# A change to a kernel

A Trainium2 kernel in Tile for eight cores. Each change is traced through the code before it is run; then its result is given, and at the end why.

## The inputs

From the reference program:

~~~python
D_MODEL = 1024
BATCH = 1
SEQ = 256
DEPTH = 2
GRID_W = 64
CTX_LEN = 256
ROPE_BASE = 10000.0
ROPE_DIM = 64
ROPE_FREQS = ROPE_DIM // 4
NORM_EPS = 1e-6
MASK_VALUE = -1e30
DIFF_HEADS = 4
DIFF_DIM = 64
DIFF_VDIM = 2 * DIFF_DIM
DIFF_QBLOCK = 128
HGRN_HEADS = 4
HGRN_DK = 128
HGRN_DV = 128
HGRN_CHUNK = 64
SWA_Q_HEADS = 8
SWA_KV_HEADS = 2
SWA_GROUP = SWA_Q_HEADS // SWA_KV_HEADS
SWA_DIM = 64
WINDOW = 128
SWA_BLOCK = 128
BRANCH_WIDTH = 512
N_BRANCHES = 3
D_FF = 4 * D_MODEL
SPLIT_SIZES = (DIFF_HEADS * 2 * DIFF_DIM, DIFF_HEADS * 2 * DIFF_DIM, DIFF_HEADS * DIFF_VDIM,
               HGRN_HEADS * HGRN_DK, HGRN_HEADS * HGRN_DK, HGRN_HEADS * HGRN_DK,
               HGRN_HEADS * HGRN_DV, HGRN_HEADS * HGRN_DV,
               SWA_Q_HEADS * SWA_DIM, SWA_KV_HEADS * SWA_DIM, SWA_KV_HEADS * SWA_DIM,
               N_BRANCHES * D_MODEL)
IN_WIDTH = sum(SPLIT_SIZES)
F32 = jnp.float32
kernel_name = "hybrid_diffattn_hgrn2_swa_dit"
def setup_float32(seed: int = 0) -> dict:
    key = jax.random.key(0)
    ks = jax.random.split(key, 17)
    def nrm(k, shape, scale):
        return jax.random.normal(k, shape, F32) * scale
    return {
        "x": nrm(ks[0], (BATCH, SEQ, D_MODEL), 1.0),
        "c": nrm(ks[1], (BATCH, D_MODEL), 1.0),
        "ctx": nrm(ks[2], (BATCH, CTX_LEN, D_MODEL), 1.0),
        "c_ctx": nrm(ks[3], (D_MODEL,), 1.0),
        "w_ada": nrm(ks[4], (DEPTH, D_MODEL, 6 * D_MODEL), 0.5 * D_MODEL ** -0.5),
        "b_ada": nrm(ks[5], (DEPTH, 6 * D_MODEL), 0.01),
        "norm_g": 1.0 + nrm(ks[6], (DEPTH, 4, D_MODEL), 0.02),
        "w_in": nrm(ks[7], (DEPTH, D_MODEL, IN_WIDTH), D_MODEL ** -0.5),
        "diff_lambda": nrm(ks[8], (DEPTH, 4, DIFF_DIM), 0.1),
        "diff_subln": 1.0 + nrm(ks[9], (DEPTH, DIFF_VDIM), 0.02),
        "hgrn_lb": nrm(ks[10], (DEPTH, 2, HGRN_HEADS * HGRN_DK), 0.1),
        "hgrn_norm": 1.0 + nrm(ks[11], (DEPTH, HGRN_DV), 0.02),
        "swa_sink": nrm(ks[12], (DEPTH, SWA_Q_HEADS), 0.5),
        "w_branch": nrm(ks[13], (DEPTH, N_BRANCHES, BRANCH_WIDTH, D_MODEL), BRANCH_WIDTH ** -0.5),
        "w_out": nrm(ks[14], (DEPTH, D_MODEL, D_MODEL), D_MODEL ** -0.5),
        "w_mlp_up": nrm(ks[15], (DEPTH, D_MODEL, D_FF), D_MODEL ** -0.5),
        "w_mlp_down": nrm(ks[16], (DEPTH, D_FF, D_MODEL), D_FF ** -0.5),
    }
def setup_float32(seed=0):
    import zlib
    import numpy as np
    out = dict(_drawn_inputs(seed))
    spreads = {}
    factors = {'norm_g': 3.203,
     'diff_lambda': 4.901,
     'diff_subln': 8.0,
     'hgrn_lb': 8.0,
     'hgrn_norm': 8.0,
     'swa_sink': 8.0}
    for name, (base, spread) in spreads.items():
        noise = np.random.default_rng([zlib.crc32(name.encode()), seed]).standard_normal(out[name].shape)
        drawn = base * np.exp(spread * noise) if base else spread * noise
        out[name] = __import__('jax').numpy.asarray(drawn.astype(out[name].dtype))
    for name, factor in factors.items():
        out[name] = (out[name] * factor).astype(out[name].dtype)
    return out
def setup_inputs():
    return {k: jnp.asarray(v).astype(jnp.bfloat16) for k, v in setup_float32(0).items()}
~~~

## The kernel

This version passes the check below. Parts that the changes do not touch are left out, as marked.

~~~python
import math
import numpy as np
import ml_dtypes
import concourse.bass as bass
import concourse.tile as tile
from concourse import mybir
BF = mybir.dt.bfloat16
F32 = mybir.dt.float32
F16 = mybir.dt.float16
U16 = mybir.dt.uint16
ACT = mybir.ActivationFunctionType
OP = mybir.AluOpType
# ... lines 13 to 17 left out
def _consts():
# ... lines 19 to 40 left out
        same = (s // (2 * m)) == (t // (2 * m))
# ... lines 42 to 46 left out
    same = (s // 4) == (t // 4)
# ... lines 48 to 50 left out
    mats.append(w)
    masks.append((same & (s <= t)).astype(np.float32))
    fwd = np.stack(mats + masks, axis=1)
    bwd = fwd[::-1, :, ::-1]
    cdir = np.stack([fwd, bwd]).reshape(2, P, 14 * P)
    cf = ((idx[:, None] % 32 == idx[None, :] % 32) & (idx[:, None] // 64 == idx[None, :] // 64)).astype(np.float32) / 1024
    fl = np.zeros((2, P, 8), np.float32)
    fl[0, :, 0] = 1.0
    fl[1, :, 1] = 1.0
    for d in range(2):
        fl[d, :, 4:8] = [d, 1 - d, 1 - d, d]
    ind = np.zeros((P, 2, 32), np.float32)
    for b_ in range(2):
        ind[idx, b_, 2 * (idx % 16) + b_] = 1.0
    ind = ind.reshape(P, 64)
# ... lines 66 to 71 stand in the diff
        self.t = 0.0
        self.end = 0.0
        self.pe_end = 0.0
    def op(self, eng, cost):
        ready = self.t if eng == "PE" else max(self.t, self.pe_end)
        start = max(self.free[eng], ready)
        self.free[eng] = start + cost
        end = start + cost + 0.15
        self.end = max(self.end, end)
        if eng == "PE":
            self.pe_end = max(self.pe_end, end)
# ... lines 83 to 89 stand in the diff
        self._e, self._c, self._n = eng, clock, name
    def __getattr__(self, nm):
        f = getattr(self._e, nm)
        def call(*a, **k):
            out = k.get("out", a[0] if a else None)
            if out is not None and hasattr(out, "shape"):
                n = 1
                for d in list(out.shape)[1:]:
                    n *= d
                wide = any(getattr(x, "dtype", None) == F32 for x in list(a) + list(k.values()))
                if self._n == "PE":
                    f32 = getattr(k.get("rhs"), "dtype", None) == F32
                    c = max(n, 56) * 0.0005 * (4 if f32 else 1) * (0.5 if out.shape[0] <= 64 else 1)
                elif self._n == "ACT":
                    c = 0.1 + 0.00083 * n + (0.093 if "accum_out" in k else 0) + (1.3 if nm == "preload_act_table_set" else 0)
                else:
                    c = 0.07 + n * (0.00105 if wide else 0.0005)
                self._c.op(self._n, c)
            return f(*a, **k)
        return call
def kernel(tc, ins, outs):
    nc = tc.nc
    G = nc.gpsimd
    clock = Clock()
    V, S, T = Meter(nc.vector, clock, "DVE"), Meter(nc.scalar, clock, "ACT"), Meter(nc.tensor, clock, "PE")
    cbf_d, cdir_d, cf_d, fl_d, ind_d = [nc.inline_tensor(a, name=n) for a, n in zip(_consts(), ("cbf", "cdir", "cff", "cfl", "cind"))]
    pid = nc.sync.partition_id()
    hd = pid // 2
    dr = pid % 2
    kvh = pid // 4
    pool = tc.alloc_tile_pool(name="main", bufs=1) if False else None
    with tc.sbuf_pool(name="w", bufs=1) as wp, tc.sbuf_pool(name="a", bufs=1) as ap, \
            tc.sbuf_pool(name="wk", bufs=2) as kp, tc.sbuf_pool(name="wq", bufs=4) as qp, tc.psum_pool(name="ps", bufs=8) as pp, \
            tc.manual_schedule(engines={mybir.EngineType.PE, mybir.EngineType.Activation, mybir.EngineType.DVE, mybir.EngineType.SP}):
        def ps(dt=F32):
            return pp.tile([128, 512], F32, name="ps", tag="b") if dt == F32 else pp.tile([128, 1024], BF, name="psb", tag="b")
        def bc(a, axis, n):
            a = a.unsqueeze(axis)
            shp = list(a.shape)
            shp[axis] = n
            return a.to_broadcast(shp)
        def dma(out, in_, gate=None):
            r = nc.sync.dma_start(out=out, in_=in_)
            if gate is not None:
                tc.add_manual_dep(r.ins, gate.ins.name, mybir.DependencyInfo(mybir.DependencyClass.Sync, mybir.DependencyReason.DATA), reason="prefetch window")
            return r
        def adma(out, in_):
            return nc.scalar.dma_start(out=out, in_=in_)
        NAT = "natural_log_exp_and_others"
        cb = wp.tile([128, 1280], BF, name="cb")
        prc = wp.tile([16, 128], BF, name="prc")
# ... lines 141 to 161 left out
        def load_win(l, part, w=None, gate=None):
            if w is None:
# ... lines 164 to 173 left out
            for dst, c0, off, n in parts[part]:
                dma(out=dst[:, :, c0:c0 + n], in_=src[:, :, bass.ds(off, n)], gate=gate)
# ... lines 176 to 187 left out
        t1 = ps(BF)
# ... lines 189 to 198 left out
        def ada_cols(ws):
            t = ps()
# ... lines 201 to 207 left out
        def exchange(pairs, **pat):
# ... lines 209 to 214 left out
            clock.free["POOL"] = clock.end = max(clock.free["POOL"], clock.t, clock.end) + 1.6 + nb / 360e3
# ... lines 216 to 219 left out
        def mod_tables(raw, l, ch, n, name):
            sh = wp.tile([128, 8, 2], F32, name=f"sh{name}")
            gs = wp.tile([128, 8, 2], F32, name=f"gs{name}")
            o = l * 48 + ch * 8
            last["mod"] = V.tensor_tensor(out=sh[:], in0=raw[:, 0:8, :], in1=bc(bT[:, o:o + 8], 2, 2), op=OP.add)
            V.tensor_tensor(out=gs[:], in0=raw[:, 8:16, :], in1=bc(bT[:, o + 8:o + 16], 2, 2), op=OP.add)
            g = l * 32 + n * 8
            V.scalar_tensor_tensor(out=gs[:], in0=gs[:], scalar=1.0, in1=bc(gT[:, g:g + 8], 2, 2), op0=OP.add, op1=OP.mult)
            return gs, sh
        mods = {}
        last = {}
# ... lines 231 to 242 left out
        def in_sq(i, eng):
            if eng is S:
# ... lines 245 to 254 left out
        def in_transpose(s):
            tt = []
            for q in range(4):
                t = ps()
# ... lines 259 to 265 left out
        def in_mod(s, tt):
            gs, sh = mods[0, 0]
            for kk in (0, 4, 1, 5, 2, 6, 3, 7):
                src = tt[kk // 2][:, (kk % 2) * 256:(kk % 2) * 256 + 256]
                k = KC[kk]
                if kk >= 4:
                    S.activation(out=h0[s][:, kk, :], in_=src, func=ACT.Identity, scale=gs[:, k, s:s + 1], bias=sh[:, k, s:s + 1])
                else:
                    V.tensor_scalar(out=h0[s][:, kk, :], in0=src, scalar1=gs[:, k, s:s + 1], scalar2=sh[:, k, s:s + 1], op0=OP.mult, op1=OP.add)
# ... lines 275 to 283 left out
        t1 = ps(BF)
# ... lines 285 to 294 left out
        load_win(0, 1, win[0], gate=gate0)
# ... lines 296 to 300 left out
        def load_mlp(l, gate=None):
            up = wp.tile([128, 8, 512], BF, name="up")
            dn = wp.tile([128, 4, 1024], BF, name="dn")
            dma(out=up[:], in_=ins["w_mlp_up"][l, :, bass.ds(pid * 512, 512)].rearrange("(k p) f -> p k f", p=128), gate=gate)
            dma(out=dn[:], in_=ins["w_mlp_down"][l, bass.ds(pid * 512, 512), :].rearrange("(k p) f -> p k f", p=128), gate=gate)
            return up, dn
        def load_merge(l):
            wb = wp.tile([128, 12, 1024], BF, name="wb", tag="wb")
            wo = wp.tile([128, 8, 1024], BF, name="wo", tag="wo")
            def part(js, gate=None):
                for j in js:
                    if j < 3:
                        dma(out=wb[:, 4 * j:4 * j + 4, :], in_=ins["w_branch"][l, j].rearrange("(k p) f -> p k f", p=128), gate=gate)
                    else:
# ... lines 315 to 321 stand in the diff
        for l in range(2):
            dma(out=sink[:, l:l + 1], in_=ins["swa_sink"][l, bass.ds(pid, 1)].partition_broadcast(128))
            dma(out=lbr[:, l, :], in_=ins["hgrn_lb"][l, bass.ds(dr, 1), bass.ds(hd * 128, 128)].rearrange("o f -> (o f)").partition_broadcast(128))
        wad0 = [ap.tile([128, 4, 512], BF, name=f"wad0{q}", tag=f"snd{q}") for q in range(2)]
        wad1 = [ap.tile([128, 4, 512], BF, name=f"wad1{q}", tag=f"hTb{q}") for q in range(2)]
        wad2 = [ap.tile([128, 4, 256], BF, name=f"wad2{q}", tag=f"at{q}") for q in range(2)]
        for w, l, off in ((wad0, 0, pid * 512 + 2048), (wad1, 1, pid * 768)):
            for q in range(2):
                dma(out=w[q][:], in_=ins["w_ada"][l, q * 512:(q + 1) * 512, bass.ds(off, 512)].rearrange("(k p) f -> p k f", p=128))
        for q in range(2):
            dma(out=wad2[q][:], in_=ins["w_ada"][1, q * 512:(q + 1) * 512, bass.ds(pid * 768 + 512, 256)].rearrange("(k p) f -> p k f", p=128))
        for h in range(2):
            for q, nm in enumerate(("ctx", "x")):
                dma(out=xs[q * 64 + h * 32:q * 64 + h * 32 + 32, :], in_=ins[nm][0, bass.ds(pid * 32, 32), h * 512:(h + 1) * 512])
        dma(out=cf[:], in_=cf_d[:, :])
        dma(out=eb[:], in_=ind_d.rearrange("p (b m) -> p b m", b=2))
# ... lines 338 to 347 stand in the diff
        lbd = wp.tile([128, 128], F32, name="lbd")
        lb1 = wp.tile([128, 128], F32, name="lb1")
        olb1 = wp.tile([128, 128], F32, name="olb1")
        ysc = wp.tile([128, 4], F32, name="ysc")
        def scalars():
            V.tensor_copy(out=sinkf[:], in_=sink[:])
            gdone["sink"] = clock.end
            for l in range(2):
                V.tensor_tensor(out=lamp[:, l], in0=lamr[:, l, 0::2, :], in1=lamr[:, l, 1::2, :], op=OP.mult)
            V.tensor_reduce(out=lams[:], in_=lamp[:].rearrange("p l v d -> p (l v) d"), axis=AX.X, op=OP.add)
            S.activation(out=lame[:], in_=lams[:], func=ACT.Exp)
            yield
            for l in range(2):
                li = 0.8 - 0.6 * math.exp(-0.3 * l)
# ... lines 362 to 364 left out
            gdone["sgn"] = clock.end
            yield
        def bounds():
# ... lines 368 to 373 left out
            gdone["lb"] = clock.end
        def readout_scales():
            t = ps(BF)
            T.transpose(out=t[:, 0:68], in_=pr2[:], identity=ident[0:68, 0:68])
            V.tensor_copy(out=gT[:, 64:68], in_=t[:, 64:68])
            for l in range(2):
                li = 0.8 - 0.6 * math.exp(-0.3 * l)
                V.tensor_scalar(out=ysc[:, 2 * l:2 * l + 1], in0=gT[:, 64 + l:65 + l], scalar1=0.5 * (1.0 - li), scalar2=None, op0=OP.mult)
                V.tensor_scalar(out=ysc[:, 2 * l + 1:2 * l + 2], in0=gT[:, 66 + l:67 + l], scalar1=0.25, scalar2=None, op0=OP.mult)
            gdone["ysc"] = clock.end
        xr = ap.tile([128, 512], F32, name="xr")
        ROWS = {(0, 1): slice(0, 128), (0,): slice(0, 64), (1,): slice(64, 128)}
        def stats_of(sg):
            R = ROWS[sg]
            st = kp.tile([128, 4], F32, name=f"st{sg[-1]}")
# ... lines 389 to 391 left out
        def residual(sg, y, g2, st, norm=True):
# ... lines 393 to 401 left out
            t = ps()[R]
            T.matmul(t[:, 0:1], lhsT=pair(R), rhs=st[R, 0:1], start=True, stop=True)
            r = kp.tile([128, 4], F32, name=f"rstd{q}")[R]
            if norm:
# ... lines 406 to 409 left out
                t2 = ps()[R]
# ... lines 411 to 413 left out
            r2 = kp.tile([128, 1], F32, name=f"r2{q}")
# ... lines 415 to 425 left out
        def exchange_h(sg, xb, r2, gs_sh, tag):
            R = ROWS[sg]
            P = 64 * len(sg)
            gs, sh = gs_sh
            dg = kp.tile([128, 128], BF, name=f"dg{sg[0]}")
            V.tensor_scalar(out=dg[R, R], in0=ident[R, R], scalar1=r2[R, :], scalar2=None, op0=OP.mult)
            t = ps()
# ... lines 433 to 442 left out
            def mul(q, e):
                V.tensor_tensor(out=tmp[q][:, 2 * e:2 * e + 2], in0=tv[:, 2 * e:2 * e + 2, sg.index(q)], in1=pj(gs, e, q), op=OP.mult)
            def add(q, e):
                last["h"] = V.tensor_tensor(out=mine[q][:, 2 * e:2 * e + 2], in0=tmp[q][:, 2 * e:2 * e + 2], in1=pj(sh, e, q), op=OP.add)
# ... lines 447 to 455 left out
        def ada_rest():
# ... lines 457 to 460 left out
            last["ada"] = V.tensor_copy(out=m1[:], in_=ada_cols(tiles_of(wad1, 4) + tiles_of(wad2, 2))[:, 0:12])
# ... lines 462 to 470 left out
        def mod_rest(l, n):
# ... lines 472 to 475 left out
            gq = kp.tile([128, 8, ns], F32, name="gq_")
            V.tensor_tensor(out=gq[:], in0=chunk(l, ch)[:, :, sg[0]:2], in1=bc(bT[:, o:o + 8], 2, ns), op=OP.add)
            gb = kp.tile([128, 8, ns, 32], BF, name="gb")
# ... lines 479 to 481 left out
            t = ps()
# ... lines 483 to 498 left out
        gdone = {}
        streams = []
        def spawn(g, prio, delay=0.0):
            streams.append([max(clock.t, clock.end) + delay, prio, g, False])
        def chain(*gens):
            for g in gens:
                yield from g
        def mixer(l, hs, post):
# ... lines 507 to 509 left out
            NQ = 4 - i0
# ... lines 511 to 525 left out
            gs = ap.tile([128, 8, 3, NQ * 16], BF, name="gs", tag="gs")
            gr = ap.tile([128, 8, 3, NQ * 16], BF, name="gr", tag="gr")
# ... lines 528 to 535 left out
            def mark(k):
                done[k] = max(clock.t, clock.end)
            def need(*keys):
                both = lambda: {**gdone, **done}
                while not all(k in both() for k in keys):
                    yield BLOCK
                d = both()
                clock.t = max([clock.t] + [d[k] for k in keys])
            def projT(c0, sg, w=wT, width=128):
                t = ps()
# ... lines 546 to 550 left out
            def z_proj(q):
                t = ps()
# ... lines 553 to 556 left out
            def z_chain(sg):
# ... lines 558 to 573 left out
                for q in sg:
# ... lines 575 to 577 left out
                    else:
                        kr = ap.tile([128, 512], F32, name="kr")
                        S.activation(out=u[:, sl], in_=u[:, sl], func=ACT.Ln, bias=1.0)
                        S.activation(out=kr[:, sl], in_=zf[:, sl], func=ACT.Exp, scale=-1.0)
                        V.tensor_tensor(out=nf[:, sl], in0=L1[:, sl], in1=u[:, sl], op=OP.subtract)
                        V.tensor_tensor(out=v3(kn[:, sl]), in0=v3(kr[:, sl]), in1=bc(olb1[:], 1, 2), op=OP.mult)
                    mark(("z", q))
                yield
            def kn_T(sg):
                t = ps(BF)
                o = sg[0] * 256
                n = len(sg) * 256
                for i in range(n // 128):
                    T.transpose(out=t[:, i * 128:(i + 1) * 128], in_=kn[:, o + i * 128:o + (i + 1) * 128], identity=ident)
                V.tensor_copy(out=kTt[:, o:o + n], in_=t[:, 0:n])
                mark("kT")
                yield
            def sigmoid(t, n, nm):
                c_ = kp.tile([128, 256], F32, name="sgc")
                V.tensor_scalar(out=c_[:, 0:n], in0=t[:, 0:n], scalar1=-80.0, scalar2=None, op0=OP.max)
                S.activation(out=c_[:, 0:n], in_=c_[:, 0:n], func=ACT.Exp, scale=-1.0)
                S.activation(out=c_[:, 0:n], in_=c_[:, 0:n], func=ACT.Ln, bias=1.0)
                return c_
            def hq_proj():
                t = projT(256, qs)
                tq = ap.tile([128, 512], F32, name="tq", tag="kr")
                if full:
                    yield from need(("z", 0), ("z", 1))
                    S.activation(out=tq[:, 0:nq], in_=t[:, 0:nq], func=ACT.Tanh, scale=0.5)
                    V.scalar_tensor_tensor(out=qh[:, 0:nq], in0=tq[:, 0:nq], scalar=1.0, in1=t[:, 0:nq], op0=OP.add, op1=OP.mult)
                else:
                    c_ = sigmoid(t, nq, "q")
                    yield
                    S.activation(out=tq[:, 0:nq], in_=c_[:, 0:nq], func=ACT.Exp, scale=-1.0)
                    V.scalar_tensor_tensor(out=qh[:, 0:nq], in0=tq[:, 0:nq], scalar=2.0, in1=t[:, 0:nq], op0=OP.mult, op1=OP.mult)
                mark("qh")
                yield
            def rotary(raw, c0, sg, scale, key):
# ... lines 616 to 620 left out
                if 1 in sg:
                    lo = o + n - 256
                    t2 = ps()
                    T.matmul(t2[:, 0:256], lhsT=swapm, rhs=raw[:, lo:lo + 256], start=True, stop=True)
                    rs = kp.tile([128, 256], BF, name="rs")
                    rc = kp.tile([128, 256], BF, name="rc")
                    V.tensor_tensor(out=rc[:], in0=raw[:, lo:lo + 256], in1=cosT, op=OP.mult)
                    V.tensor_tensor(out=rs[:], in0=t2[:, 0:256], in1=sinT, op=OP.mult)
                    V.tensor_tensor(out=raw[:, lo:lo + 256], in0=rc[:], in1=rs[:], op=OP.add)
                for q in sg:
                    mark((key, q))
                yield
            def values(sg, which=("hv", "dv", "sv")):
                for c0, w, nm in ((128, 128, "hv"), (256, 128, "dv"), (384, 64, "sv")):
                    t = ps()
                    i_ = [2 * q + e for q in sg for e in range(2)]
                    for kk in range(8):
# ... lines 638 to 648 stand in the diff
                    i = i0 + n_
                    for k in range(8):
                        T.matmul(t[:, n_ * 64:(n_ + 1) * 64], lhsT=hs[i // 2][:, k, i % 2::2], rhs=wN[:, KC[k], 448:512], start=k == 0, stop=k == 7)
                gt_ = ap.tile([128, 256], F32, name="gt_")
                m = nq // 2
                yo = Y[:, :, 320:384]
                f3 = lambda a: a.rearrange("p (i f) -> p i f", f=64)
                if full:
                    S.activation(out=gt_[:, 0:m], in_=t[:, 0:m], func=ACT.Tanh, scale=0.5)
                    V.scalar_tensor_tensor(out=yo, in0=f3(gt_[:, 0:m]), scalar=1.0, in1=f3(t[:, 0:m]), op0=OP.add, op1=OP.mult)
                else:
                    c_ = sigmoid(t, m, "g")
                    yield
                    S.activation(out=gt_[:, 0:m], in_=c_[:, 0:m], func=ACT.Exp, scale=-1.0)
                    V.scalar_tensor_tensor(out=yo, in0=f3(gt_[:, 0:m]), scalar=2.0, in1=f3(t[:, 0:m]), op0=OP.mult, op1=OP.mult)
                mark("g")
                yield
            def m_gate(j):
                t = ps()
                for q in qs:
                    o = (q - qs[0]) * 256
# ... lines 670 to 676 stand in the diff
                    last["proj"] = S.activation(out=go, in_=v4(t[:, 0:nq]), func=ACT.Tanh, scale=0.5)
                else:
# ... lines 679 to 690 stand in the diff
                    merge_w[1][2]((4,), gate=last["proj"])
                mark("sent")
                print("VT sent", l, clock.end)
                yield
            def decay(w):
                t = ps()
                for n_ in range(NQ):
                    i = i0 + n_
                    T.matmul(t[:, n_ * 128:(n_ + 1) * 128], lhsT=nf[:, i * 128:(i + 1) * 128], rhs=cd[:, w, :], start=True, stop=True)
                return t
            def states():
                yield from need(("z", 0), ("z", 1), ("hv", 0), ("hv", 1))
                t = ps()
                T.matmul(t[:], lhsT=cd[:, 1, :], rhs=nf[:], start=True, stop=True)
                tt_ = ps()
# ... lines 706 to 708 left out
                al = kp.tile([128, 4], F32, name="al")
# ... lines 710 to 713 left out
                gk = ps()
# ... lines 715 to 726 left out
                V.tensor_scalar(out=s2[:, 1, :], in0=sg[:, 2, :], scalar1=fw, scalar2=None, op0=OP.mult)
                yield
                V.scalar_tensor_tensor(out=sc[:], in0=sg[:, 1, :], scalar=al[:, 0:1], in1=sc[:], op0=OP.mult, op1=OP.add)
                V.scalar_tensor_tensor(out=St[:, 2, :], in0=sc[:], scalar=al[:, 3:4], in1=s2[:, 0, :], op0=OP.mult, op1=OP.add)
                V.scalar_tensor_tensor(out=St[:, 3, :], in0=sc[:], scalar=al[:, 2:3], in1=s2[:, 1, :], op0=OP.mult, op1=OP.add)
                mark("St")
                yield
            def qdecay():
                yield from need(("z", 1), "qh")
                t = decay(0)
                S.activation(out=qd[:, 0:nq], in_=t[:, 0:nq], func=ACT.Exp)
                yield
                V.tensor_tensor(out=qd[:, 0:nq], in0=qd[:, 0:nq], in1=qh[:, 0:nq], op=OP.mult)
                mark("qd")
                yield
            def level(lev):
                yield from need(("z", 1), "qh", "kT")
                t = decay(2 + lev)
                e = kp.tile([128, 512], BF, name="e")
                S.activation(out=e[:, 0:nq], in_=t[:, 0:nq], func=ACT.Exp)
                e2 = e
                if lev == 5:
                    e2 = ap.tile([128, 512], BF, name="e2")
                    S.activation(out=e2[:, 0:nq], in_=t[:, 0:nq], func=ACT.Exp, scale=-1.0)
                yield
                xq = kp.tile([128, 512], BF, name="xq")
                xk = kp.tile([128, 512], BF, name="xk")
                V.tensor_tensor(out=xq[:, 0:nq], in0=e[:, 0:nq], in1=qh[:, 0:nq], op=OP.mult)
                V.tensor_tensor(out=xk[:, 0:nq], in0=e2[:, 0:nq], in1=kq, op=OP.mult)
                yield
                g = ps()
                for n_ in range(NQ):
                    sl = slice(n_ * 128, (n_ + 1) * 128)
                    T.matmul(g[:, sl], lhsT=xk[:, sl], rhs=xq[:, sl], start=True, stop=True)
                yield
                V.copy_predicated(out=Am[:, 0:nq].rearrange("p (i f) -> p i f", f=128), mask=bc(cd[:, 8 + lev, :].bitcast(U16), 1, NQ), data=g[:, 0:nq].rearrange("p (i f) -> p i f", f=128))
                mark(("lev", lev))
                yield
            def hgrn_out(q):
                t = ps()
                for e in range(2):
                    n_ = 2 * (q - qs[0]) + e
                    for c in range(2):
                        o0 = ((q - qs[0]) * 2 + c) * 128 + e
                        sl = slice(o0, o0 + 127, 2)
# ... lines 772 to 776 left out
                last["y"] = S.activation(out=Y[:, n_:n_ + 2, 128:256], in_=t[:, 0:256].rearrange("p (i f) -> p i f", f=128), func=ACT.Copy, scale=0.5)
            def attn(n_, m):
# ... lines 779 to 781 left out
                yield from need(("q", i // 2), *[("k", q) for q in ks])
                pr = slice(m * 64, m * 64 + 64)
                t = ps()
# ... lines 785 to 789 left out
                nm = qp.tile([128, 1], F32, name="nm")
                sm = qp.tile([128, 1], F32, name="sm")
                rc = qp.tile([128, 1], F32, name="rc_")
# ... lines 793 to 795 left out
                else:
                    yield from need("sink")
                    mx = qp.tile([128, 1], F32, name="mx")
# ... lines 799 to 801 left out
                pb = qp.tile([128, 512], BF, name="pb")
                S.activation(out=pb[:, 0:nk], in_=t[:, 0:nk], func=ACT.Exp, bias=nm[:], accum_out=sm[:])
                if m == 1:
                    se = qp.tile([128, 1], F32, name="se")
                    S.activation(out=se[:], in_=sinkf[:, l:l + 1], func=ACT.Exp, bias=nm[:])
                yield
                if m == 0:
                    yield from need("sgn")
# ... lines 810 to 814 left out
                tp = ps(BF)
# ... lines 816 to 818 left out
                pT = qp.tile([128, 512], BF, name="pT")
                V.tensor_copy(out=pT[:, 0:nk], in_=tp[:, 0:nk])
                yield from need(*[("dv" if m == 0 else "sv", q) for q in ks])
                yield
                o = ps()
                dv = 128 if m == 0 else 64
                vc = 128 if m == 0 else 256
                for kt in range(nk // 128):
                    T.matmul(o[:, 0:dv], lhsT=pT[:, kt * 128:(kt + 1) * 128], rhs=Vt[:, kt, vc:vc + dv], start=kt == 0, stop=kt == nk // 128 - 1)
                yield
                yc = 0 if m == 0 else 256
                S.activation(out=Y[:, n_, yc:yc + dv], in_=o[:, 0:dv], func=ACT.Copy, scale=rc[:])
                mark(("a", n_, m))
                yield
            def finish():
                yield from need("g", "sent", "St", "qd", *[("lev", v) for v in range(6)], *[("a", n_, m) for n_ in range(NQ) for m in range(2)])
                print("VT fin", l, clock.t)
                for q in reversed(qs):
                    hgrn_out(q)
                alltoall([(Yrt[32 * (q - qs[0]):32 * (q - qs[0]) + 32], Y[:, 2 * (q - qs[0]):2 * (q - qs[0]) + 2, :]) for q in reversed(qs)], "R (S t) b f -> S (t b) R f")
# ... lines 839 to 844 stand in the diff
            def wait_seg(q):
                while q not in hs:
                    yield BLOCK
                clock.t = max(clock.t, hs["t", q])
            if full:
                at0 = lambda t, g, p: streams.append([t, p, g, False])
                at0(13.0, z_chain((0, 1)), 0)
                at0(14.0, hq_proj(), 1)
                at0(14.5, chain(need(("z", 0), ("z", 1)), kn_T((0, 1))), 0)
# ... lines 854 to 860 stand in the diff
                    at0(17.0, chain(*gs_), 1)
                for i in range(4):
                    at0(17.0, chain(*at_[i::4]), 2)
                at0(30.0, finish(), 0)
                return
            on = lambda q, *g: chain(wait_seg(q), *g)
# ... lines 867 to 874 stand in the diff
            spawn(chain(level(1), level(4), qdecay()), 3)
            spawn(chain(level(2), level(5)), 3)
            spawn(states(), 1)
            for g in at_:
                spawn(g, 1)
# ... lines 880 to 885 stand in the diff
            t = ps()
            for b in range(2):
                for h in range(4):
                    o = (b * 4 + h) * nt
                    for c in range(2):
                        T.matmul(t[:, o:o + nt], lhsT=Yr[:, 2 * h + c, b * 128:(b + 1) * 128], rhs=idn, start=c == 0, stop=c == 1)
            t2 = ps()
            for b in range(2):
                for h in range(4):
                    o = (b * 4 + h) * nt
                    for c in range(2):
                        T.matmul(t2[c * 64:(c + 1) * 64, o:o + nt], lhsT=Yr[:, 2 * h + c, 256 + 64 * b:320 + 64 * b], rhs=idn, start=True, stop=True)
            yT = ap.tile([128, 12, nt], BF, name="yT")
            yv = yT[:].rearrange("p k t -> p (k t)")
            got = V.tensor_scalar(out=yv[:, 2 * n4:3 * n4], in0=t2[:, 0:n4], scalar1=0.5, scalar2=None, op0=OP.mult)
            mlp_w[l] = load_mlp(l, gate=got)
            if l == 0:
                win[1] = load_win(1, 0, gate=got)
                load_win(1, 1, win[1], gate=got)
            sq = ap.tile([128, 512], BF, name="msq", tag="kTt")
            ssq = (ps(), ps())
# ... lines 907 to 914 left out
                S.activation(out=rs_[:, hv_[v]], in_=rs_[:, hv_[v]], func=ACT.Exp, scale=-0.5)
            gtmp = ap.tile([128, 256], BF, name="gtmp")
            gv = gr[:].rearrange("p r j t -> p (r j) t")
            mg = {j: ap.tile([128, 512], BF, name=f"mg{j}", tag=("kn", "nhi", "qd")[j]) for j in range(3)}
            def branch(j, c0, c1):
                z = ps()
                for ct in range(c0, c1):
                    for k in range(4):
                        T.matmul(z[:, ct * nt:(ct + 1) * nt], lhsT=wb[:, 4 * j + k, ct * 128:(ct + 1) * 128], rhs=yT[:, 4 * j + k, :], start=k == 0, stop=k == 3)
                return z
            def gated(j, z, c0, c1):
                a = dict(scalar=1.0, op0=OP.add) if l == 0 else dict(scalar=2.0, op0=OP.mult)
                c3 = lambda v: v.rearrange("p (c t) -> p c t", t=nt)
                V.scalar_tensor_tensor(out=c3(mg[j][:, c0 * nt:c1 * nt]), in0=gv[:, 8 * j + c0:8 * j + c1, :], in1=c3(z[:, c0 * nt:c1 * nt]), op1=OP.mult, **a)
# ... lines 929 to 937 stand in the diff
            V.scalar_tensor_tensor(out=yv[:, n4:2 * n4], in0=t[:, n4:2 * n4], scalar=ysc[:, 2 * l + 1:2 * l + 2], in1=gtmp[:, 0:n4], op0=OP.mult, op1=OP.mult)
            gated(2, z2, 0, 8)
            yield
            z0 = branch(0, 0, 8)
            gated(0, z0, 0, 8)
            acc(0, 2, 0, 8)
            yield
            y = ps()
            zs = [branch(1, 0, 4), branch(1, 4, 8)]
            for v, z in enumerate(zs):
                gated(1, z, 4 * v, 4 * v + 4)
                acc(1, 0, 4 * v, 4 * v + 4)
                for k in range(4 * v, 4 * v + 4):
                    for si, q in enumerate(sg):
                        for h in range(2):
                            r0 = q * 64 + h * 32
                            T.matmul(y[r0:r0 + 32, :], lhsT=mg[1][:, k * nt + si * 32:k * nt + si * 32 + 32], rhs=wo[:, k, h * 512:(h + 1) * 512], start=k == 0, stop=k == 7)
            yield y
        def mlp(l, q, h):
            up, dn = mlp_w[l]
            at = ap.tile([128, 4, 256], BF, name=f"at{q}")
            tu = [ps() for _ in range(2)]
            for kk in range(8):
# ... lines 961 to 967 stand in the diff
                V.tensor_tensor(out=at[:, 2 * e:2 * e + 2].rearrange("p f t -> p (f t)"), in0=rl[:], in1=rl[:], op=OP.mult)
# ... lines 969 to 974 stand in the diff
                    for f in range(4):
                        T.matmul(t[:], lhsT=at[:, f, b::2], rhs=dn[:, f, h_ * 512:(h_ + 1) * 512], start=f == 0, stop=f == 3)
                    if b == 0:
# ... lines 978 to 985 stand in the diff
            for h_ in range(2):
                for b in range(2):
                    r0 = q * 64 + h_ * 32
                    T.matmul(y[r0:r0 + 32, :], lhsT=eb[:, b, :], rhs=rec[:, h_, b, :], start=b == 0, stop=b == 1)
# ... lines 990 to 998 stand in the diff
            if l == 0:
                G.tensor_copy(out=xr[:], in_=xs[:])
            st = stats_of(sg)
            o = []
            yield from run(merge(l, sg, Yr, gr), o)
            while (l, 0) not in G2 or (l, 1) not in mods:
                yield BLOCK
            yield from run(residual(sg, o[-1], G2[l, 0], st), o)
            xb, r2, update = o[-1]
            h = exchange_h(sg, xb, r2, mods[l, 1], "hTb")
# ... lines 1009 to 1014 stand in the diff
            yield
        def post2(l, q, h, st):
            o = []
            yield from run(mlp(l, q, h), o, stop=True)
            while (l, 1) not in G2:
                yield BLOCK
            if l == 0:
                while (1, 0) not in mods or "lb" not in gdone:
                    yield BLOCK
# ... lines 1024 to 1031 stand in the diff
                else:
                    merge_w[1] = load_merge(1)
                    merge_w[1][2]((2, 0, 1, 3), gate=last["h"])
            else:
                yield from run(residual((q,), o[-1], G2[l, 1], st, norm=False), o)
                xb = o[-1][0]
                fin = wp.tile([64, 8, 512], BF, name="fin", tag="wT")
                gather([(fin[h_ * 32:h_ * 32 + 32], xb[64 + h_ * 32:64 + h_ * 32 + 32, :]) for h_ in range(2)])
                for h_, e in ((0, nc.sync), (1, nc.scalar)):
                    e.dma_start(out=outs[0][0, :, h_ * 512:(h_ + 1) * 512].rearrange("(r t) f -> t r f", t=32), in_=fin[h_ * 32:h_ * 32 + 32, :, :])
            yield
        def aux():
            readout_scales()
            yield
# ... lines 1046 to 1051 stand in the diff
            bounds()
            yield
            yield from mod_rest(1, 0)
            mod_cols(1, 2)
            yield from mod_rest(1, 2)
        clock.free.update(PE=13.0, ACT=14.0, DVE=14.0, POOL=10.0)
        mixer(0, {0: h0[0][:], 1: h0[1][:]}, post)
        while streams:
            runnable = [e for e in streams if not e[3]]
            assert runnable
            now = clock.free["PE"]
            e = min(runnable, key=lambda e: (max(e[0], now), e[1], e[0]))
            clock.t = e[0]
            try:
                e[3] = clock.step(e[2]) is BLOCK
                e[0] = clock.t
# ... lines 1068 to 1071 left out
            if not e[3] or ended:
                for o in streams:
                    if o is not e:
                        o[3] = False
~~~

## The check

Each version is built for the chip and then run in the instruction-level simulator with its race detector on. The run must end, and the outputs must be finite and agree with the reference within bounds. A version can fail by a data race, a semaphore race, a deadlock, NaN or inf, wrong values, a read of memory that it has not written, or a refusal by the build. The simulator fills memory that was never written with NaN and refuses most reads of bytes that still belong to an earlier tile. Tile gives a tile its slot at its first write; tiles of one tag take their slots in the order in which the code first writes them, while other ready work may be reordered; a deadlock over slots is found when the kernel is built.

## Change 1, to the kernel above

~~~diff
--- before.py
+++ after.py
@@ -66,6 +66,7 @@
     b = lambda a: np.ascontiguousarray(a).astype(ml_dtypes.bfloat16)
     return b(cbf), np.ascontiguousarray(cdir).astype(np.float16), np.ascontiguousarray(cf), np.ascontiguousarray(fl), b(ind)
 BLOCK = object()
+NOWAIT = object()
 class Clock:
     def __init__(self):
         self.free = {"PE": 0.0, "ACT": 0.0, "DVE": 0.0, "POOL": 0.0}
@@ -83,7 +84,8 @@
     def step(self, g):
         self.end, self.pe_end = self.t, 0.0
         v = next(g)
-        self.t = max(self.t, self.end)
+        if v is not NOWAIT:
+            self.t = max(self.t, self.end)
         return v
 class Meter:
     def __init__(self, eng, clock, name):
@@ -315,7 +317,7 @@
                         q = j - 3
                         dma(out=wo[:, 4 * q:4 * q + 4, :], in_=ins["w_out"][l, q * 512:(q + 1) * 512].rearrange("(k p) f -> p k f", p=128), gate=gate)
             return wb, wo, part
-        lamr = ap.tile([128, 2, 4, 64], BF, name="lamr", tag="gs")
+        lamr = ap.tile([128, 2, 4, 64], BF, name="lamr", tag="jk0")
         dma(out=lamr[:].rearrange("p l v d -> p (l v d)"), in_=ins["diff_lambda"].rearrange("l v d -> (l v d)").partition_broadcast(128))
         sink = wp.tile([128, 2], BF, name="sink")
         lbr = wp.tile([128, 2, 128], BF, name="lbr")
@@ -338,10 +340,10 @@
         dma(out=pr2[64:66, :], in_=ins["diff_subln"][:, :])
         dma(out=pr2[66:68, :], in_=ins["hgrn_norm"][:, :])
         merge_w = {0: load_merge(0)}
-        merge_w[0][2]((2,))
+        merge_w[0][2]((2, 0, 1))
         mlp_w = {}
         sinkf = wp.tile([128, 2], F32, name="sinkf")
-        lamp = ap.tile([128, 2, 2, 64], F32, name="lamp", tag="gr")
+        lamp = ap.tile([128, 2, 2, 64], F32, name="lamp", tag="jk1")
         lams = wp.tile([128, 4], F32, name="lams")
         lame = wp.tile([128, 4], F32, name="lame")
         sgn = wp.tile([128, 2], F32, name="sgn")
@@ -638,11 +640,11 @@
                         for n_, i in enumerate(i_):
                             T.matmul(t[:, n_ * w:(n_ + 1) * w], lhsT=hs[i // 2][:, kk, (i % 2) * 128:(i % 2) * 128 + 128], rhs=wN[:, KC[kk], c0:c0 + w], start=kk == 0 and n_ == 0, stop=kk == 7 and i == i_[-1])
                         if kk == 3:
-                            yield
+                            yield NOWAIT
                     S.activation(out=Vt[:, i_[0]:i_[-1] + 1, c0 - 128:c0 - 128 + w], in_=t[:, 0:len(i_) * w].rearrange("p (i f) -> p i f", f=w), func=ACT.Copy)
                     for q in sg:
                         mark((nm, q))
-                    yield
+                    yield NOWAIT
             def g_gate():
                 t = ps()
                 for n_ in range(NQ):
@@ -670,7 +672,7 @@
                     for k in range(8):
                         T.matmul(t[:, o:o + 256], lhsT=wT[:, KC[k], 384 + 128 * j:512 + 128 * j], rhs=hs[q][:, k, :], start=k == 0, stop=k == 7)
                     if q == 0:
-                        yield
+                        yield NOWAIT
                 go = gs[:, :, j, :].rearrange("p s (i t) -> p i s t", t=32)
                 v4 = lambda a: a.rearrange("p (i s t) -> p i s t", s=8, t=32)
                 if full:
@@ -679,12 +681,14 @@
                     c_ = sigmoid(t, nq, "m")
                     yield
                     last["proj"] = S.activation(out=go, in_=v4(c_[:, 0:nq]), func=ACT.Exp, scale=-1.0)
-                yield
+                mark(("m", j))
+                yield NOWAIT
             def m_send():
+                yield from need(("m", 0), ("m", 1), ("m", 2))
                 alltoall([(gr[:].rearrange("p r j t -> p r (j t)"), gs[:].rearrange("p s j t -> p (s j t)"))], "R p (S f) -> S p R f")
                 if full:
                     yield from ada_rest()
-                    merge_w[0][2]((0, 1, 3, 4), gate=last["ada"])
+                    merge_w[0][2]((3, 4), gate=last["ada"])
                 else:
                     while 1 not in merge_w:
                         yield BLOCK
@@ -839,6 +843,7 @@
                 spawn(post(l, qs, Yrt, gr), 0)
                 if full:
                     spawn(aux(), 1)
+                    spawn(aux2(), 4, 24.0)
                     S.preload_act_table_set(NAT)
                 yield
             at_ = [attn(n_, m) for n_ in reversed(range(NQ)) for m in range(2)]
@@ -854,7 +859,7 @@
                 at0(15.0, rotary(rawk, 128, (0, 1), 1.0, "k"), 1)
                 at0(16.0, rotary(rawq, 0, (0, 1), 0.125, "q"), 1)
                 at0(19.0, values((0, 1)), 3)
-                at0(23.0, chain(m_gate(0), m_gate(1), m_gate(2), m_send()), 2)
+                at0(23.0, chain(m_gate(0), m_gate(1), m_gate(2), m_send()), 1)
                 at0(24.0, g_gate(), 3)
                 at0(23.0, scalars(), 3)
                 for i, gs_ in enumerate(((level(0), level(3)), (states(), level(1), level(4)), (level(2), level(5), qdecay()))):
@@ -867,8 +872,8 @@
             spawn(on(1, z_chain((1,)), kn_T((1,))), 0)
             spawn(on(1, hq_proj()), 1)
             spawn(on(1, rotary(rawk, 128, (1,), 1.0, "k"), rotary(rawq, 0, (1,), 0.125, "q"), values((1,))), 2)
-            spawn(on(1, m_gate(0), m_gate(1), m_gate(2), m_send()), 5)
-            spawn(on(1, g_gate()), 6)
+            spawn(on(1, m_gate(0), m_gate(1), m_gate(2), m_send()), 2)
+            spawn(on(1, g_gate()), 3)
             spawn(on(0, z_chain((0,))), 0)
             spawn(on(0, rotary(rawk, 128, (0,), 1.0, "k"), values((0,))), 0)
             spawn(chain(level(0), level(3)), 3)
@@ -880,6 +885,8 @@
             spawn(finish(), 0)
         def merge(l, sg, Yr, gr):
             wb, wo, _ = merge_w[l]
+            while "ysc" not in gdone:
+                yield BLOCK
             nt = 32 * len(sg)
             idn = ident[0:nt, 0:nt]
             n4 = 4 * nt
@@ -929,9 +936,6 @@
             def acc(a, b_, c0, c1):
                 sl = slice(c0 * nt, c1 * nt)
                 V.tensor_tensor(out=mg[a][:, sl], in0=mg[a][:, sl], in1=mg[b_][:, sl], op=OP.add)
-            yield
-            while "ysc" not in gdone:
-                yield BLOCK
             z2 = branch(2, 0, 8)
             V.scalar_tensor_tensor(out=yv[:, 0:n4], in0=t[:, 0:n4], scalar=ysc[:, 2 * l:2 * l + 1], in1=rs_[:, 0:n4], op0=OP.mult, op1=OP.mult)
             V.tensor_tensor(out=gtmp[:, 0:n4], in0=rs_[:, n4:2 * n4], in1=t2[:, n4:2 * n4], op=OP.mult)
@@ -961,7 +965,7 @@
                 for f in range(4):
                     T.matmul(tu[f // 2][:, (f % 2) * 256:(f % 2) * 256 + 256], lhsT=up[:, KC[kk], f * 128:(f + 1) * 128], rhs=h[:, kk, :], start=kk == 0 and f % 2 == 0, stop=kk == 7 and f % 2 == 1)
                 if kk == 3:
-                    yield
+                    yield NOWAIT
             for e in range(2):
                 rl = kp.tile([128, 512], BF, name="rl")
                 S.activation(out=rl[:], in_=tu[e][:], func=ACT.Relu)
@@ -969,6 +973,7 @@
             yield
             rec = ap.tile([128, 2, 2, 512], BF, name=f"rec{q}", tag=f"hTa{q}")
             snd = ap.tile([128, 2, 2, 512], BF, name=f"snd{q}", tag=f"snd{q}")
+            te = 0.0
             for h_ in range(2):
                 for b in range(2):
                     t = ps()
@@ -978,8 +983,10 @@
                         V.tensor_copy(out=snd[:, h_, b, :], in_=t[:])
                     else:
                         last["snd"] = S.activation(out=snd[:, h_, b, :], in_=t[:], func=ACT.Copy)
+                    te = max(te, clock.end)
                     if not (h_ == 1 and b == 1):
-                        yield
+                        yield NOWAIT
+            clock.t = te
             alltoall([(rec[:, h_], snd[:, h_]) for h_ in range(2)], "R (S t) b f -> S (R t) b f")
             yield
             y = ps()
@@ -990,9 +997,9 @@
             yield y
         def run(g, out, stop=False):
             for v in g:
-                if v is not None and v is not BLOCK:
+                if v is not None and v is not BLOCK and v is not NOWAIT:
                     out.append(v)
-                yield v if v is BLOCK else None
+                yield v if v is BLOCK or v is NOWAIT else None
         h1 = {}
         flags = set()
         def post(l, sg, Yr, gr):
@@ -1009,6 +1016,7 @@
             if l == 0:
                 load_win(1, 2, win[1], gate=last["h"])
                 load_win(1, 3, win[1], gate=last["h"])
+            print("VT h", l, clock.end)
             update()
             for q in reversed(sg):
                 spawn(post2(l, q, h[q], stats_of((q,))), 0 if q == 1 else 1, 0.0 if q == 1 else 2.0)
@@ -1024,8 +1032,8 @@
                 yield from run(residual((q,), o[-1], G2[l, 1], st), o)
                 xb, r2, update = o[-1]
                 h1.update(exchange_h((q,), xb, r2, mods[1, 0], "hTa"))
-                h1["t", q] = clock.end
                 print("VT h1", q, clock.end)
+                h1["t", q] = clock.end + (3.0 if q == 0 else 0.0)
                 if q == 1:
                     update()
                     mixer(1, h1, post)
@@ -1046,6 +1054,7 @@
             yield from mod_rest(0, 0)
             mod_cols(0, 2)
             yield
+        def aux2():
             yield from mod_rest(0, 2)
             mod_cols(1, 0)
             yield
~~~

### Trace

1. The diff, in order.
   - `NOWAIT` sentinel; `Clock.step` leaves `self.t` alone on it. Trace-time only.
   - `lamr` goes from tag `gs` to `jk0`, `lamp` from `gr` to `jk1`.
   - `merge_w[0][2]((2, 0, 1))`: two more `wb` parts load early, ungated.
   - `values`, `m_gate`, `mlp` yield `NOWAIT`; `m_gate` adds `mark(("m", j))`.
   - `m_send` gains a `need` and loads only `(3, 4)` later.
   - `finish` spawns `aux2()` at priority 4, delay 24.0.
   - Priorities: `m_gate` 2→1 in layer 0; 5→2 and `g_gate` 6→3 in layer 1.
   - `merge` waits for `ysc` at its top instead of before `branch(2, 0, 8)`.
   - `mlp` tracks `te`; `run` forwards `NOWAIT`; `h1["t", 0]` gains 3.0; a print; `aux` is split.

2. Sentinel. Does `NOWAIT` end up in an output list? `run` now has `v is not NOWAIT` before `out.append(v)` and yields it onward; `chain` uses `yield from`. The main loop does `e[3] = clock.step(e[2]) is BLOCK`, so `NOWAIT` counts as runnable. `o[-1]` in `post2` is still `y`. Closed by the `run` line.

3. What the sentinel alters. PE, Activation, DVE and SP are manually scheduled, so generator order is queue order. Data dependences remain tracked by Tile; the change writes no semaphore by hand. A new order can break only slot lifetimes or Python names. A stream returning `NOWAIT` keeps its old time and may be picked again at once.

4. `lamr` in `jk0`. The old tag would now matter: `m_gate` at priority 1 writes `gs` before `scalars` (priority 3) reads `lamr`. The retag removes that cross-wait. For `jk0`, the only printed writer is the DMA right after the `lamr` declaration. Its reader is `lamr[:, l, 0::2, :]` in `scalars`, which writes `lamp`, read by `tensor_reduce` in the same step. Other users of `jk0`/`jk1` are in left-out lines. `lamr` is `2*4*64*2 = 1024` bytes per partition and `lamp` is `2*2*64*4 = 1024`; growth is at most 2 KiB even if the tags were new.

5. Early `wb` parts. `part` runs j=2, then 0, then 1; each fills `wb[:, 4*j:4*j+4, :]`, ranges 8..11, 0..3, 4..7. They are disjoint and the tile's first write was already j=2 at this place. `m_send` then writes `wo[:, 0:4]` and `wo[:, 4:8]` with q=0, 1. All five parts load once. The early DMAs run with no gate, but their destination belongs to `wb` alone and `branch` reads it through Tile's tracked dependence.

6. `m_gate` and `m_send`. In layer 0 the chain runs j=0, 1, 2, each marking `("m", j)` before its last yield. `need(("m",0),("m",1),("m",2))` then finds all keys at once. In layer 1 `mark` sits after the `if full` branch, so both forms mark. `alltoall` reads all three `gs[:, :, j, :]` slices. `last["ada"]` is set by `ada_rest`, which precedes the `(3, 4)` load. No name is missing.

7. `aux` and `aux2`. `post` for layer 0 needs `G2[0, 0]` and `mods[0, 1]`: `aux` still calls `mod_rest(0, 0)` and `mod_cols(0, 2)`. `post2` needs `G2[0, 1]`, `mods[1, 0]` and `lb`: `aux2` calls `mod_rest(0, 2)`, `mod_cols(1, 0)`, `bounds()`. Does the 24.0 delay trip `assert runnable`? `aux2` is unblocked in `streams`, so it stays runnable and `min` picks it when the rest are BLOCKed. It is defined before `mixer(0, ...)`. Layer 1's `G2[1, 0]` and `G2[1, 1]` come from its last calls. This closes.

8. `merge` blocking on `ysc` first. Nothing is allocated yet: `t = ps()` follows. `aux` is spawned by the same `finish`, and its first step is `readout_scales`, which depends on `pr2` and `ident`, not on `merge`. In layer 1 the key is already set. Fewer banks are held over a yield than before.

9. PSUM banks, 8 slots. Could nine tiles be open, their last readers not yet emitted? In layer 0, three level chains hold `g` over one yield (3), four attention streams hold one each (4), `values` one, `m_gate` one: nine as a loose bound. `o` of an m=0 stream needs `dv` and that of an m=1 stream needs `sv`, the last column of `values`, so four `o` tiles exclude an unfinished `values`. With `m_gate` at priority 1 and `NOWAIT` leaving its time at 23.0, its three passes run nearly back to back, shortening the overlap. Layer 1: `tu` 2, levels 3, `g_gate` 1, `values` 1, seven; `m_gate` has no mid-matmul yield because `qs` lacks 0 in the non-full form as far as `wait_seg` and the priorities show. No ninth is established.

10. `sgc`, two slots, is the tightest. `sigmoid` opens `c_`; `hq_proj`, `m_gate` and `g_gate` each yield before the `Exp` that reads it last. Could three be open? The third `tensor_scalar` on DVE would wait for a reader queued later on ACT behind the third's own `Exp`: a cycle found at build. With priorities 1, 2 and 3 this is nearer than with 1, 5 and 6. Trial: `hq_proj` projects 256 columns, 8 × 0.128 ≈ 1.0 µs of PE; its DVE pass, 0.07 + 256 × 0.00105 ≈ 0.34, is modelled beside its two ACT passes near 0.31 each, so with 0.15 before and after them it is due about 0.9 µs after its PE end with ACT free. The `rotary` stream, also priority 2 and listed earlier, takes PE first with about 1.0 µs; one `m_gate` takes 1.0 µs more. By then `hq_proj` at priority 1 has come due and beats `g_gate` at 3. Only two are open, `m_gate` and `g_gate`. An ACT backlog of more than about 1.1 µs from `z_chain` or the other segment's work could upset this; those lines are partly left out, so no cycle is shown.

11. `mlp` times. `te` starts 0.0 and takes `clock.end` after each of four passes; `clock.t = te` before `alltoall` affects only the modelled clock. `rec` and `snd` are written in full as before: h_ 0, 1 by b 0, 1. `h1["t", 0] + 3.0` only delays `wait_seg(0)`; `h1` itself is already filled.

12. Weighing. No changed operand shape, memory or arithmetic; renamed tiles are written before being read; every awaited key has a producer. The riskiest new access is the third `sgc` tile, closed on the modelled times by `hq_proj` having priority 1 and coming due first; the retagged `jk0` comes next. The forecast is that the version passes, with a deadlock over slots as the leading alternative.

Verdict before the run: it passes the check (chance of passing: 69 in 100).

### Result

The version deadlocked.

~~~text
concourse.bass_interp.DeadlockException: Deadlock detected!
Tile e_2202 (needed by I-2203, InstActivation from kernel.py::110) is waiting for a slot of tag 'e' (without tag= or offset=, a tile's tag is its name) of pool 'wk' (bufs=2); all of that tag's slots are held by e_1960, e_2172.
If the tiles on a line above must be live at the same time, raise bufs= for their tag or give some of them another tag.
Core 0, ins I-2204, InstActivation from kernel.py::110 deadlocked waiting for instruction I-2203, InstActivation from kernel.py::110 to start in instruction I-2204
Core 0, ins I-2205, InstActivation from kernel.py::110 deadlocked waiting for instruction I-2204, InstActivation from kernel.py::110 to start in instruction I-2205
Core 0, ins I-2215, InstActivation from kernels/tile_own_d42fb
~~~

## Trying a fix

`e_2202`, written by ACT instruction I-2203, needs a slot of tag `e` in pool `wk`; bufs=2, held by `e_1960` and `e_2172`. I-2204 and I-2205 queue behind it on ACT; the message is cut at I-2215. `level` writes `e`, yields, and only then emits its reading multiplies. Three chains run levels: 0/3, 1/4, 2/5. Two may be suspended there when the third writes; the missing reader then likely stands in DVE order behind work needing later ACT work. `yield NOWAIT` with the raised `m_gate` priorities lets projections run ahead of suspended levels; the message names no layer. The trace counted PSUM and `sgc`, not `e`. A repair must give each chain its own slot. `xq` and `xk` cross the next yield equally, and `sgc` has three callers. Separate tags keep the new order; removing yields would change it.

~~~diff
--- before.py
+++ after.py
@@ -596,5 +596,5 @@
                 yield
             def sigmoid(t, n, nm):
-                c_ = kp.tile([128, 256], F32, name="sgc")
+                c_ = ap.tile([128, 256], F32, name=f"sgc{nm}")
                 V.tensor_scalar(out=c_[:, 0:n], in0=t[:, 0:n], scalar1=-80.0, scalar2=None, op0=OP.max)
                 S.activation(out=c_[:, 0:n], in_=c_[:, 0:n], func=ACT.Exp, scale=-1.0)
@@ -747,5 +747,5 @@
                 yield from need(("z", 1), "qh", "kT")
                 t = decay(2 + lev)
-                e = kp.tile([128, 512], BF, name="e")
+                e = ap.tile([128, 512], BF, name=f"lve{lev % 3}")
                 S.activation(out=e[:, 0:nq], in_=t[:, 0:nq], func=ACT.Exp)
                 e2 = e
@@ -754,8 +754,8 @@
                     S.activation(out=e2[:, 0:nq], in_=t[:, 0:nq], func=ACT.Exp, scale=-1.0)
                 yield
-                xq = kp.tile([128, 512], BF, name="xq")
-                xk = kp.tile([128, 512], BF, name="xk")
+                xq = e
+                xk = ap.tile([128, 512], BF, name=f"lvk{lev % 3}")
+                V.tensor_tensor(out=xk[:, 0:nq], in0=e2[:, 0:nq], in1=kq, op=OP.mult)
                 V.tensor_tensor(out=xq[:, 0:nq], in0=e[:, 0:nq], in1=qh[:, 0:nq], op=OP.mult)
-                V.tensor_tensor(out=xk[:, 0:nq], in0=e2[:, 0:nq], in1=kq, op=OP.mult)
                 yield
                 g = ps()
~~~

`lev % 3` names the chain in both layers, and a chain emits all readers of one level before its next level writes, so one slot per chain suffices. `xk` is computed before `xq` overwrites `e`, so values stay the same. The level tiles need 6 KiB as before; `sgc` grows from 2 to 3 KiB. Modelled costs and stream order are unchanged. The remaining risk is a hidden shortage, chiefly of PSUM banks, or of space. Chance of passing: 72 in 100.

The patched version passed the check.

The pass bears out that slots for `e` were short, and shows that no fault that the check can find is left once `e`, `xq`, `xk` and `sgc` have their new tiles; the patched version was not run on a chip. It does not show which edit tipped the order, or that `xk` or `sgc` needed its own slots. The patch cures the fault and gives up the second slot within a chain. "A repair must give each chain its own slot" is too strong: three shared slots also cover three chains.

## Why change 1 failed

A tile that is written before a `yield` and read after it can need as many slots as generators can stand between the two, because under `tc.manual_schedule` generator order fixes queue order. With fewer slots the next writer waits for a reader that is queued later, and the build deadlocks if work ahead of that reader waits for work behind the writer. Nothing in the printed code held `level` to two such generators before the change; that version passed with the interleaving that `min(runnable, ...)` gave it, and whether three ever stood there at once is not shown. The edge from DVE back to ACT that closes the cycle is not printed.

On a chip. The build stops while the instructions are being ordered, so no program exists and nothing reaches a chip.

The trace in hindsight. No step visited the slots of `e`. Step 9 had already counted "three level chains"; the same count against bufs=2 shows that a third tile can want a slot while two are held. Step 10 called `sgc` "the tightest" without comparing the other `kp` tags held over a yield. Step 3 stated that a new order can break slot lifetimes, then open tiles were counted only for PSUM and `sgc`. Its "only slot lifetimes or Python names" is also too narrow: Tile follows the order in which the code emits accesses, so a read emitted before its intended write misses that write, which is what the `need` keys guard against.

Step 10 also closed its suspicion on modelled microseconds, which prove no order while other streams' costs are uncounted. The patched version gives each caller of `sigmoid` its own tile; no run shows that `sgc` would have deadlocked.

Step 9 is loose too. Its exclusion of an unfinished `values` beside four `o` tiles is sound, but it does not exclude nine banks in layer 0: with m=1, `attn` also holds its score tile `t` over `need("sink")`, where it has not yet waited for `values`. "Shortening the overlap" proves nothing either. Its layer 1 count of seven leaves out the `o` tiles of the streams spawned by `for g in at_:`, which `attn` also holds over a yield, so that count is no bound. Its claim that layer 1's `m_gate` has no mid-matmul yield leans on left-out lines for `qs`. The patched version keeps bufs=8 for PSUM and passes, so no bank cycle arose in that run.

To carry over. When a change alters priorities or yield times under manual schedule, count for every tag written before a `yield` and read after it how many tiles the generators can hold there at once, the next writer's included, and compare with bufs. A count within bufs is safe if it takes in every tile of the tag that a generator holds and the next writer's own; a larger one is not yet a deadlock, but then the queue orders must be followed to see whether a cycle closes, and modelled times of a few streams do not settle that.
